# A change to a kernel

A Trainium2 kernel in raw Bass. Each change is traced through the code before it is run; then its result is given, and at the end why.

## The inputs

From the reference program:

~~~python
D_MODEL = 1024
BATCH = 1
SEQ = 512
DEPTH = 1
ATTN_HEADS = 8
ATTN_KV_HEADS = 2
ATTN_HEAD_DIM = 64
Q_PER_KV = ATTN_HEADS // ATTN_KV_HEADS
WINDOW = 128
ATTN_BLOCK = WINDOW
ATTN_WIDTH = ATTN_HEADS * ATTN_HEAD_DIM
KV_WIDTH = ATTN_KV_HEADS * ATTN_HEAD_DIM
HGRN_HEADS = 4
HGRN_KEY_DIM = 128
HGRN_VAL_DIM = 128
HGRN_WIDTH = HGRN_HEADS * HGRN_VAL_DIM
HGRN_KEY_WIDTH = HGRN_HEADS * HGRN_KEY_DIM
HGRN_CHUNK = 32
MIX_WIDTH = ATTN_WIDTH + HGRN_WIDTH
IN_SPLITS = [ATTN_WIDTH, KV_WIDTH, KV_WIDTH, HGRN_KEY_WIDTH, HGRN_KEY_WIDTH, HGRN_WIDTH, HGRN_WIDTH]
IN_WIDTH = sum(IN_SPLITS)
N_GROUPS = 4
EXPERTS_PER_GROUP = 8
N_EXPERTS = N_GROUPS * EXPERTS_PER_GROUP
TOP_K = 2
EXPERT_FF = D_MODEL // 4
NORM_EPS = 1e-6
NEG_INF = -1e30
CTX_LEN = 256
GRID_W = 64
SGU_WIDTH = 1024
SGU_GROUPS = 8
SGU_GROUP_DIM = SGU_WIDTH // SGU_GROUPS
CHUNK = 128
TINY_DIM = 64
ATTN_BLOCK_2 = 128
ROPE_BASE = 10000.0
NA_HEADS = 16
NA_HEAD_DIM = 32
NA_WIDTH = NA_HEADS * NA_HEAD_DIM
def setup_inputs(seed=0):
    out = dict(first_inputs(seed))
    for name, value in second_inputs(seed + 1).items():
        if name != "x":
            out[name + "_2"] = value
    return out
def setup_inputs(seed=0):
    import zlib
    import numpy as np
    out = dict(_drawn_inputs(seed))
    spreads = {}
    factors = {'ln1_pre': 2.955,
     'ln1_post': 3.207,
     'ln2_post': 13.303,
     'attn_out_norm': 3.31,
     'hgrn_lb': 8.0,
     'hgrn_out_norm': 3.701,
     'b_router_group': 8.0,
     'b_router_expert': 3.698,
     'b_in_2': 15.474,
     'sgu_ln_b_2': 82.647,
     'na_rpb_2': 29.793,
     'attn_sinks': 8.0,
     'ctx_2': 25.84,
     'b_ada_2': 3.023,
     'sgu_ln_g_2': 9.554,
     'sgu_b_s_2': 9.303,
     'c_ctx_2': 6.795,
     'tiny_w_o_2': 3.37,
     'b_router_2': 3.001}
    for name, (base, spread) in spreads.items():
        noise = np.random.default_rng([zlib.crc32(name.encode()), seed]).standard_normal(out[name].shape)
        drawn = base * np.exp(spread * noise) if base else spread * noise
        out[name] = __import__('jax').numpy.asarray(drawn.astype(out[name].dtype))
    for name, factor in factors.items():
        out[name] = (out[name] * factor).astype(out[name].dtype)
    return out
~~~

## The kernel

This version passes the check below. Parts that the changes do not touch are left out, as marked.

~~~python
import concourse.bass as bass
from concourse import mybir
from contextlib import ExitStack
F32 = mybir.dt.float32
F32R = mybir.dt.float32r
I32 = mybir.dt.int32
U32 = mybir.dt.uint32
ALU = mybir.AluOpType
ACT = mybir.ActivationFunctionType
AXX = mybir.AxisListType.X
EPS = 1e-6
NEG = -1e30
class Queue:
    def __init__(self, sem):
        self.sem, self.items, self.n = sem, [], 0
    def do(self, fn, *toks):
        self.n += 1
        self.items.append((fn, tuple(flat(toks)), self.sem, 1))
        return (self.sem, self.n)
    def load(self, fn, sem, *toks):
        self.items.append((fn, tuple(flat(toks)), sem, 16))
    def last(self):
        return (self.sem, self.n)
    def emit(self, eng, seen):
        for fn, toks, sem, inc in self.items:
# ... lines 26 to 30 left out
class Loop:
    def __init__(self, queues, count, limit, toks, mark, read, soft, lazy, ahead):
# ... lines 33 to 36 left out
        self.queues, self.count, self.limit, self.toks = queues, count, limit, tuple(flat(toks))
        self.index = None
        self.per = {}
        for q in queues:
            for _, _, sem, inc in q.items:
                self.per[id(sem)] = (sem, self.per.get(id(sem), (sem, 0))[1] + inc)
    def emit(self, eng, which, seen):
# ... lines 44 to 50 left out
        for _, toks, _, _ in items:
            before(toks)
        if which == 4:
            for s, _ in self.per.values():
# ... lines 55 to 58 left out
        if items:
            with eng.If(n > 0):
                with eng.Fori(0, n) as i:
                    self.index = i
                    for s, k in self.per.values():
                        if id(s) in self.soft or id(s) in self.lazy:
                            continue
                        eng.wait_ge(s, i * k + 1)
                        eng.sem_inc(self.mark, 1)
                    done = {}
                    for fn, toks, sem, inc in items:
                        for s, v in toks:
                            if id(s) in self.per and done.get(id(s), -1) < v:
                                eng.wait_ge(s, i * self.per[id(s)][1] + (v + (id(s) not in self.soft)))
                                done[id(s)] = v
# ... lines 74 to 80 left out
def flat(toks):
    for t in toks:
        if t is None:
            continue
        if isinstance(t, list):
# ... lines 86 to 90 left out
        self.ap, self.free = ap[:, :], None
class Turn:
    def __init__(self, banks):
        self.banks, self.i = banks, 0
    def next(self):
        self.i += 1
        return self.banks[(self.i - 1) % len(self.banks)]
def build(nc, a, out):
    ctx = ExitStack()
    with ctx:
# ... lines 101 to 106 left out
        PE, AC, DV, PO, SP = queues("")
        phases.append([PE, AC, DV, PO, SP])
        pe, act, dve, pool, sp = nc.tensor, nc.scalar, nc.vector, nc.gpsimd, nc.sync
        def snap():
            return [q.last() for q in (PE, AC, DV, PO) if q.n]
# ... lines 112 to 114 left out
        psum = [Bank(ctx.enter_context(nc.psum_tensor(f"ps{i}", [128, 512], F32))) for i in range(8)]
        top = [0]
        def mem(n, at=None):
            if at is None:
                at = top[0]
                top[0] += n
            assert at + n <= ARENA
            return A[:, at:at + n]
        def tensor_at(name, n, dt, word):
            return nc.alloc_sbuf_tensor_at(name, [128, n], dt, offset=A_AT + 4 * word)[:, :]
        def cut(ap, k):
            return ap.rearrange("p (a b) -> p a b", a=k)
        NS = 6
        ring = [mem(2048) for _ in range(NS)]
        ringsem = [sem(f"s_ring{i}") for i in range(NS + 6)]
        freed = [None] * (NS + 6)
        uses = [0] * (NS + 6)
        turn = list(range(NS))
        def stream(src, n=2048):
            i = turn.pop(0)
            turn.append(i)
            uses[i] += 1
            dst = ring[i][:, 0:n]
            SP.load(lambda: sp.dma_start(dst, src), ringsem[i], freed[i])
            return i, dst, (ringsem[i], 16 * uses[i])
        def widen(extra, toks):
            for i, at in enumerate(extra):
                ring[NS + i:NS + i + 1] = [A[:, at:at + 2048]]
                freed[NS + i] = toks
                turn.insert(i, NS + i)
        def group(name, pairs):
            s = sem(name)
            for dst, src in pairs:
                AC.load(lambda d=dst, r=src: act.dma_start(d, r), s)
            return (s, 16 * len(pairs))
        X = mem(4096)
        HT_AT = top[0]
        HT = mem(4096)
        ACC_AT = top[0]
        ACC = mem(4096)
        SCR_AT = top[0]
        SCR = mem(4096)
        GA = mem(1024)
        MSA = mem(1024)
        MS = [MSA[:, 512 * i:512 * i + 512] for i in range(2)]
        CW = [cut(mem(256), 8) for _ in range(2)]
# ... lines 161 to 172 left out
        MOD1 = mem(48)
# ... lines 174 to 183 left out
        ones = mem(128)
        LOW = top[0]
        x3, ht3, acc3, scr3 = (cut(v, n) for v, n in ((X, 4), (HT, 8), (ACC, 4), (SCR, 4)))
        s_x = sem("s_xin")
        SP.load(lambda: sp.dma_start(x3, a["x"].rearrange("(t p) d -> p t d", p=128)), s_x)
        t_x = (s_x, 16)
# ... lines 190 to 194 left out
        def mm(pairs, outap, toks, start=True, stop=True, check=False):
            def fn():
                for i, (l, r) in enumerate(pairs):
                    z = pe.matmul(outap, l, r, start=start and i == 0, stop=stop and i == len(pairs) - 1,
                                  skip_group_check=check)
                return z
            return PE.do(fn, *toks)
        def bc(ap, shape):
            return ap.broadcast_to(shape)
        allb = Turn(psum)
        d_c1 = AC.do(lambda: act.activation(MC1, cact1, ACT.Silu), g0)
        d_c2 = AC.do(lambda: act.activation(cut(MC2, 8), cact2, ACT.Silu), g0)
# ... lines 207 to 211 left out
        mod_of = [(a["ada1"], MOD1, bada1, 1), (a["ada2"], MOD2, bada2, 2)]
        ms_free, mod_n, mod_late = [None, None], [0], [None]
        d_mod = {}
        def mod_pair(layer, sec, half):
            src, MOD, bias, width = mod_of[layer]
            b = allb.next()
            for i in range(2):
                slot, w, t = stream(src[sec * 4 + half * 2 + i])
# ... lines 220 to 226 left out
                freed[slot] = d = PE.do(fn, t, d_cw, b.free)
            m = mod_n[0] % 2
            mod_n[0] += 1
            b.free = e = AC.do(lambda: act.activation(MS[m], b.ap, ACT.Copy), d, ms_free[m])
            mod_flush()
            def finish():
                b = allb.next()
                for c in range(4):
                    d = mm([(MS[m][:, c * 128:(c + 1) * 128], SEL[:, 0:width])], b.ap[:, c * width:(c + 1) * width],
                           [e, b.free])
                ms_free[m] = d
                c0 = sec * 8 + half * 4
                o = cut(MOD[:, c0 * width:(c0 + 4) * width], 4)
                b.free = d_mod[layer, sec] = DV.do(lambda: dve.tensor_tensor(
                    o, cut(b.ap[:, 0:4 * width], 4), bc(bias[:, c0:c0 + 4].unsqueeze(2), [128, 4, width]), ALU.add), d, g0)
# ... lines 242 to 247 left out
        def mods(n):
            for _ in range(min(n, len(mod_todo))):
                mod_pair(*mod_todo.pop(0))
        def spread(layer, sec, G, toks):
            _, MOD, _, width = mod_of[layer]
            for c in range(8):
                col = MOD[:, (sec * 8 + c) * width:(sec * 8 + c) * width + 1]
                dd = DV.do(lambda c=c, col=col: dve.tensor_scalar(G[:, c * 128:(c + 1) * 128], ident, col, None, ALU.mult),
                           d_mod[layer, sec], toks)
            for half in range(2):
                b = allb.next()
                g = G[:, half * 512:(half + 1) * 512]
                d = mm([(ones, g)], b.ap, [dd, rowsem, b.free])
                b.free = last = DV.do(lambda g=g, b=b: dve.tensor_copy(g, b.ap), d)
            return last
        def row(name, k=128):
            return a[name].partition_broadcast(k)
        def rstd(ss, r, n, width, toks):
            d = DV.do(lambda: dve.tensor_scalar(r, ss, 1.0 / width, EPS, ALU.mult, ALU.add), *toks)
            d = AC.do(lambda: act.activation(r, r, ACT.Sqrt), d)
            return DV.do(lambda: dve.reciprocal(r, r), d)
        def sumsq(views, junk, ss, toks, junktok=None):
            each = toks if len(toks) == len(views) else [toks] * len(views)
            for i, v in enumerate(views):
# ... lines 272 to 278 stand in the diff
            ds = [DV.do(lambda t=t: dve.tensor_scalar(xn[:, t, :], xv[:, t, :], r[:, t:t + 1], None, ALU.mult), d)
                  for t in range(nt)]
            for k in range(8):
                b = allb.next()
                for t in range(nt):
# ... lines 284 to 292 stand in the diff
                b = allb.next()
                for t in range(4):
                    d = PE.do(lambda k=k, t=t, b=b: pe.transpose(b.ap[:, t * 128:(t + 1) * 128], srcs(t, k), ident),
                              toks, b.free)
                if eng is AC:
                    b.free = AC.do(lambda k=k, b=b: act.activation(dst[:, k, :], b.ap, ACT.Copy), d)
                else:
                    b.free = DV.do(lambda k=k, b=b: dve.tensor_copy(dst[:, k, :], b.ap), d)
                ds.append(b.free)
            return ds
        rowsem = group("s_rows", [
            (hmask, a["hmask"]), (scanm, a["scanm"]), (sinks, row("sinks")), (wr1, a["wr1"]), (wr2, a["wr2"]),
            (br1, row("br1")), (br2, row("br2")), (iotas, a["iotas"]), (ltri, a["ltri"]), (eidx, a["eidx"]), (iota128, a["iota128"]), (rope, a["rope"]), (ones, a["ones"])])
        mods(4)
        mod_flush()
        d_m1 = d_mod[0, 1]
        def scale_cols(MOD, s, g, dst, width, j, toks):
            sc = cut(MOD, 6 * 8)[:, s * 8:(s + 1) * 8, j] if width > 1 else MOD[:, s * 8:(s + 1) * 8]
            return DV.do(lambda: dve.scalar_tensor_tensor(dst, sc, 1.0, g, ALU.add, ALU.mult), toks)
# ... lines 312 to 318 stand in the diff
        s_z = sem("s_z")
        def zero_rows(tok):
            d = PO.do(lambda: pool.memset(ZR, 0.0))
            PO.load(lambda: pool.dma_start(Y1[32:47].rearrange("a s d -> s a d"), bc(ZR[0:64, :].unsqueeze(1), [64, 15, 1024])), s_z, d, tok)
            PO.load(lambda: pool.dma_start(Y2[64:95].rearrange("a s d -> s a d"), bc(ZR.unsqueeze(1), [128, 31, 1024])), s_z, d, tok)
        t_z = (s_z, 32)
        at = LOW
        def take(n):
            nonlocal at
            v = mem(n, at)
            at += n
            return v
        QT = cut(take(2048), 4)
        KT = take(512)
        V = cut(take(512), 4)
        QH = cut(take(2048), 4)
        FH = cut(take(2048), 4)
        VH = cut(take(2048), 4)
        GH = cut(take(2048), 4)
        ALB = cut(take(2048), 8)
        PT = cut(HT[:, 2048:4096], 16)
        LBR = take(1024)
        KD = cut(take(2048), 4)
        t_alb = group("s_alb", [(ALB, a["alibi"]), (LBR[:, 0:512], row("attn_norm")), (LBR[:, 512:1024], row("hgrn_norm"))])
        win = a["win1"]
        def feat(w, j, rhs, n, b, toks):
            return mm([(w[:, k, j * 128:(j + 1) * 128], rhs[:, k, :]) for k in range(8)], b.ap[:, 0:n],
                      [toks, b.free])
        def tokm(w, lhs, t, c0, c1, o, b, toks, bias=None):
            pairs = [(lhs[:, k, t * 128:(t + 1) * 128], w[:, k, c0:c1]) for k in range(8)]
# ... lines 349 to 388 stand in the diff
        d = DV.do(lambda: dve.tensor_tensor(lbm, lb2[:, 0:4], lb2[:, 4:8], ALU.max), g0)
        d = DV.do(lambda: dve.tensor_tensor(e0, lb2[:, 0:4], lbm, ALU.subtract), d)
        d = DV.do(lambda: dve.tensor_tensor(e1, lb2[:, 4:8], lbm, ALU.subtract), d)
        d = AC.do(lambda: act.activation(sm[:, 4:12], sm[:, 4:12], ACT.Exp), d)
        d = DV.do(lambda: dve.tensor_tensor(lbm, e0, e1, ALU.add), d)
        d = DV.do(lambda: dve.reciprocal(lbm, lbm), d)
        d = DV.do(lambda: dve.tensor_tensor(lb, e0, lbm, ALU.mult), d)
        d_lb = DV.do(lambda: dve.tensor_scalar(oml, lb, -1.0, 1.0, ALU.mult, ALU.add), d)
        turn[:] = [i for i in turn if i < 3]
        LG, B3, E3 = (cut(ring[i], 4) for i in (3, 4, 5))
        ring_free = [freed[i] for i in (3, 4, 5)]
        DC = small[:, 104:168].rearrange("p (h n) -> p h n", h=4)
        dk, db, dq, dkd, dke = [], [], [], [], []
        for h in range(4):
            d = DV.do(lambda h=h: dve.tensor_scalar(FH[:, h, :], FH[:, h, :], oml[:, h:h + 1], lb[:, h:h + 1],
                                                    ALU.mult, ALU.add), d_sig, d_lb)
            dl = AC.do(lambda h=h: act.activation(LG[:, h, :], FH[:, h, :], ACT.Ln), d, ring_free)
            dk.append(DV.do(lambda h=h: dve.tensor_scalar(FH[:, h, :], FH[:, h, :], -1.0, 1.0, ALU.mult, ALU.add), dl))
        def hgrn_head(h):
            db.append(DV.do(lambda: dve.tensor_tensor_scan(B3[:, h, :], scanm, LG[:, h, :], 0.0, ALU.mult, ALU.add),
                            dk[h], rowsem, ring_free))
            d = AC.do(lambda: act.activation(E3[:, h, :], B3[:, h, :], ACT.Exp), db[h], ring_free)
            d2 = AC.do(lambda: act.activation(KD[:, h, :], B3[:, h, :], ACT.Exp, scale=-1.0), db[h])
            dq.append(DV.do(lambda: dve.tensor_tensor(QH[:, h, :], QH[:, h, :], E3[:, h, :], ALU.mult), d, d_sig))
            d3 = DV.do(lambda: dve.tensor_copy(DC[:, h, :], E3[:, h, 31:512:32]), d)
            dkd.append(DV.do(lambda: dve.tensor_tensor(KD[:, h, :], KD[:, h, :], FH[:, h, :], ALU.mult), d2))
            d = DV.do(lambda: dve.tensor_tensor(
                cut(E3[:, h, :], 16), bc(B3[:, h, 31:512:32].unsqueeze(2), [128, 16, 32]), cut(B3[:, h, :], 16),
# ... lines 417 to 439 stand in the diff
        d_at, d_pv, d_soft = [], [], []
        def att_scores(n):
            P = PP[n % 2]
            mx, ls, es, rl = st8[n % 2]
            k0 = 0 if n else 128
            kw = 256 - k0
            old = [d_at[n - 2], d_pv[n - 2]] if n >= 2 else d_proj
            for hp in range(4):
                b = allb.next()
                for hh in range(2):
                    h = 2 * hp + hh
                    g = (h // 4) * 64
                    d = mm([(QT[g:g + 64, h % 4, n * 128:(n + 1) * 128],
                             KT[g:g + 64, n * 128 - 128 + k0:n * 128 + 128])],
                           b.ap[:, hh * 256 + k0:hh * 256 + 256], [d_q, d_k, b.free])
# ... lines 455 to 459 left out
            d2 = DV.do(lambda: dve.tensor_tensor(es, sinks, mx, ALU.subtract), d)
            d = DV.do(lambda: dve.tensor_tensor(
                P[:, :, k0:256], P[:, :, k0:256], bc(mx.unsqueeze(2), [128, 8, kw]), ALU.subtract), d)
# ... lines 463 to 465 left out
        def att_out(n):
            P = PP[n % 2]
# ... lines 468 to 474 left out
            ts = []
            prev = d_pv[n - 1] if n else d_proj
            for hp in range(4):
                b = allb.next()
# ... lines 479 to 483 left out
                if n:
                    b.free = AC.do(lambda hp=hp, b=b: act.activation(PT[:, 4 * hp:4 * hp + 4, :], cut(b.ap, 4), ACT.Copy),
                                   dd, prev)
                else:
                    b.free = AC.do(lambda hp=hp, b=b: act.activation(PT[:, 4 * hp + 1:4 * hp + 4:2, :],
                                                                   cut(b.ap, 4)[:, 1:4:2, :], ACT.Copy), dd, prev)
                ts.append(b.free)
            d_at.append(dd)
            b = allb.next()
            for h in range(8):
                g = (h // 4) * 64
                d = mm([(PT[:, 2 * h + half, :], V[:, n - 1 + half, g:g + 64]) for half in halves],
                       b.ap[:, h * 64:(h + 1) * 64], [ts, d_v, b.free])
            d_pv.append(d)
            o = acc3[:, n, 0:512]
# ... lines 499 to 501 left out
        for n in range(4):
            if n < 3:
                att_scores(n + 1)
            mods(2)
            att_out(n)
        prev = d_pv[-1]
        d_ao = DV.last()
        zero_rows(d_ao)
        ssA, rA = small[:, 96:100], small[:, 100:104]
        d = sumsq([acc3[:, n, 0:512] for n in range(4)], PT.rearrange("p a b -> p (a b)")[:, 0:512], ssA, [d_ao, prev])
        d = rstd(ssA, rA, 4, 512, [d])
        for n in range(4):
            o = acc3[:, n, 0:512]
            DV.do(lambda n=n, o=o: dve.scalar_tensor_tensor(o, o, rA[:, n:n + 1], LBR[:, 0:512], ALU.mult, ALU.mult), d)
        d_attn = DV.last()
        attn_done = [d_attn, prev, AC.last()]
        KE = B3
        d_ke = []
        for t in range(4):
            b = allb.next()
# ... lines 522 to 524 left out
            b.free = AC.do(lambda t=t, b=b: act.activation(KE[:, t, :], b.ap, ACT.Copy), d)
# ... lines 526 to 531 left out
        for t in range(4):
            b = allb.next()
            for h in range(4):
                d = mm([(KD[:, h, t * 128:(t + 1) * 128], QH[:, h, t * 128:(t + 1) * 128])],
# ... lines 536 to 538 left out
        ST = [cut(LG.rearrange("p a b -> p (a b)")[:, i * 512:(i + 1) * 512], 4) for i in range(3)]
# ... lines 540 to 546 left out
        for t in range(4):
            o = ob.next()
            for h in range(4):
                d = mm([(at3[:, t, h * 128:(h + 1) * 128], VH[:, t, h * 128:(h + 1) * 128])],
                       o.ap[:, h * 128:(h + 1) * 128], [d_a, d_vh, o.free], start=(h == 0), stop=False, check=True)
            for j in range(4):
                n = 4 * t + j
                r = slice(32 * j, 32 * j + 32)
                if n < 15:
                    b = hgrn_bank.next()
                    for h in range(4):
                        d = PE.do(lambda h=h, t=t, r=r, b=b, j=j: pe.matmul(
                            b.ap[:, h * 128:(h + 1) * 128], KE[r, t, h * 128:(h + 1) * 128],
                            VH[r, t, h * 128:(h + 1) * 128], start=True, stop=True, tile_position=(32 * j, 0)),
                            d_ke, d_vh, b.free)
                if n:
                    S = ST[n % 2]
                    for h in range(4):
                        inter[n] = PE.do(lambda h=h, t=t, j=j, r=r, S=S, o=o, n=n: pe.matmul(
                            o.ap[r, h * 128:(h + 1) * 128], QH[:, h, n * 32:n * 32 + 32], S[:, h, :],
                            start=False, stop=(j == 3), skip_group_check=True, tile_position=(0, 32 * j)), d_s)
                if n < 15:
# ... lines 569 to 571 left out
                    else:
                        dd = DV.do(lambda S=S, n=n: dve.tensor_tensor(
                            tmp, S, bc(DC[:, :, n:n + 1], [128, 4, 128]), ALU.mult), d_s)
# ... lines 575 to 577 left out
            hv = acc3[:, t, 512:1024]
            o.free = d = DV.do(lambda hv=hv, o=o: dve.tensor_copy(hv, o.ap), inter[n], d_attn)
            d_hg.append(d)
        for t in range(4):
            hv = cut(acc3[:, t, 512:1024], 4)
# ... lines 583 to 586 left out
        for t in range(4):
            hv = acc3[:, t, 512:1024]
# ... lines 589 to 591 left out
            dd = DV.do(lambda t=t, hv=hv: dve.tensor_tensor(hv, hv, GH[:, t, :], ALU.mult), dd, d_gh)
        for b in psum:
            b.free = snap()
        allb = Turn(psum)
        for i in (3, 4, 5):
            turn.append(i)
            freed[i] = snap()
        mods(len(mod_todo))
# ... lines 600 to 605 left out
        def post_row(GA, name, d_ga, dst, toks):
            AC.load(lambda: act.dma_start(dst, row(name)), s_lp, toks)
            lpn[0] += 16
            return DV.do(lambda: dve.tensor_tensor(GA, GA, dst, ALU.mult), d_ga, (s_lp, lpn[0]))
        d_ga1 = post_row(GA, "ln1_post", spread(0, 2, GA, hg_done), LP, hg_done)
        mixT = transposes(lambda t, k: acc3[:, t, k * 128:(k + 1) * 128], ht3, 8, [hg_done])
        def proj_rows(src, nb, lhs, dsts, toks, fin):
            ds = []
            for i in range(nb):
                slot, w, t = stream(src[i])
                w = cut(w, 8)
                for tp in range(2):
                    b = allb.next()
                    for tt in range(2):
                        d = tokm(w, lhs, 2 * tp + tt, 0, 256, b.ap[:, tt * 256:(tt + 1) * 256], b, [t, toks])
                    b.free = fin(i, tp, b, d)
                    ds.append(b.free)
                freed[slot] = d
            return ds
        d = proj_rows(a["wout1"], 4, ht3, None, mixT, lambda i, tp, b, d: DV.do(
            lambda: dve.tensor_copy(scr3[:, 2 * tp:2 * tp + 2, i * 256:(i + 1) * 256], cut(b.ap, 2)), d, hg_done))
        def add_normed(src, GA, toks, g):
            ss, r = small[:, 0:4], small[:, 4:8]
            dd = sumsq([src[:, t, :] for t in range(4)], HT[:, 0:1024], ss, toks, snap())
            dd = rstd(ss, r, 4, 1024, [dd])
            ds = []
            for t in range(4):
                d1 = DV.do(lambda t=t: dve.scalar_tensor_tensor(src[:, t, :], src[:, t, :], r[:, t:t + 1], GA,
                                                                ALU.mult, ALU.mult), dd, g)
                ds.append(DV.do(lambda t=t: dve.tensor_tensor(x3[:, t, :], x3[:, t, :], src[:, t, :], ALU.add), d1))
            return ds
        d_x1 = add_normed(scr3, GA, d, d_ga1)
        d_ga2 = post_row(GA, "ln2_post", spread(0, 5, GA, d_x1), LP, d_x1)
        d_g = scale_cols(MOD1, 4, ln2p, G1, 1, 0, d_m1)
        d_ht = norm_T(x3, 4, scr3, G1, MOD1[:, 24:32], ht3, d_x1, [d_g])
# ... lines 641 to 643 left out
        def router(wr, n, br, dst, toks):
            b = allb.next()
            for t in range(4):
                d = mm([(ht3[:, k, t * 128:(t + 1) * 128], cut(wr, 8)[:, k, :]) for k in range(8)],
# ... lines 648 to 650 left out
        def token_major(H, name, toks):
            s = sem(name)
            for t in range(4):
                ds = []
                for half in range(2):
                    b = allb.next()
                    for c in range(4):
                        d = PE.do(lambda t=t, c=c, half=half, b=b: pe.transpose(
                            b.ap[:, c * 128:(c + 1) * 128], ht3[:, 4 * half + c, t * 128:(t + 1) * 128], ident), toks, b.free)
                    o = scr3[:, t, half * 512:(half + 1) * 512]
                    b.free = AC.do(lambda b=b, o=o: act.activation(o, b.ap, ACT.Copy), d, toks)
                    ds.append(b.free)
                SP.load(lambda t=t: sp.dma_start(H[t * 128:(t + 1) * 128, :], scr3[:, t, :]), s, ds)
# ... lines 664 to 667 left out
        at = LOW + 1024
# ... lines 669 to 685 left out
        b, d = router(wr1, 36, br1, lg, d_ht)
        b.free = d = DV.do(lambda b=b: dve.tensor_tensor(lg, cut(b.ap[:, 0:144], 4), bc(br1.unsqueeze(1), [128, 4, 36]), ALU.add),
                           d, snap())
        d2 = DV.do(lambda: dve.memset(g8, -3.0e38), snap())
        d_hs = token_major(H1, "s_hr1", [d_ht])
# ... lines 691 to 697 left out
        d = DV.do(lambda: dve.tensor_tensor(g8[:, :, 0:4], lg[:, :, 0:4], bc(gx[:, :, 0:1], [128, 4, 4]), ALU.subtract), d2)
# ... lines 699 to 702 left out
        for g in range(4):
            dst = es8 if g == 0 else w1o
            d = DV.do(lambda g=g, dst=dst: dve.tensor_tensor(dst, lg[:, :, 4 + 8 * g:12 + 8 * g],
# ... lines 706 to 712 left out
        d = DV.do(lambda: dve.tensor_tensor(ez, e8, bc(e8[:, :, 0:1], [128, 4, 8]), ALU.subtract), d2)
# ... lines 714 to 721 left out
        for k in range(2):
            dst = we if k == 0 else w1o
            d = DV.do(lambda k=k, dst=dst: dve.tensor_tensor(dst, bc(iotas.unsqueeze(1), [128, 4, 8]),
# ... lines 725 to 729 left out
            d = DV.do(lambda k=k, dst=dst: dve.tensor_tensor(dst, dst, bc(ew[:, :, k:k + 1], [128, 4, 8]), ALU.mult), d)
# ... lines 731 to 738 left out
        def moe(experts, toks, HID, between):
# ... lines 740 to 743 left out
            first = True
            for e, (sg, su, sd, wcol, d_w) in enumerate(experts):
                sl_g, wg, tg = stream(sg)
                sl_u, wu, tu = stream(su)
                sl_d, wd, td = stream(sd)
# ... lines 749 to 751 left out
                for j in range(2):
                    b1, b2 = bg.next(), bg.next()
                    d1 = feat(wg, j, ht3, 512, b1, [tg, toks])
                    d2 = feat(wu, j, ht3, 512, b2, [tu])
                    b1.free = ds = AC.do(lambda j=j, hid=hid, b1=b1: act.activation(hid[:, j, :], b1.ap, ACT.Silu),
                                         d1, hfree[e % 2])
                    b2.free = dd = DV.do(lambda j=j, hid=hid, b2=b2: dve.tensor_tensor(hid[:, j, :], hid[:, j, :], b2.ap, ALU.mult),
                                         d2, ds)
                    dh.append(dd)
                freed[sl_g], freed[sl_u] = d1, d2
                between()
                for t in range(4):
                    for half in range(2):
                        b = bd.next()
                        d = mm([(hid[:, k, t * 128:(t + 1) * 128], wd[:, k, half * 512:(half + 1) * 512]) for k in range(2)],
                               b.ap, [td, dh, b.free])
                        o = acc3[:, t, half * 512:(half + 1) * 512]
                        if first:
                            b.free = DV.do(lambda o=o, b=b: dve.tensor_copy(o, b.ap), d, toks)
                        elif wcol is None:
                            b.free = DV.do(lambda o=o, b=b: dve.tensor_tensor(o, b.ap, o, ALU.add), d, DV.last())
                        else:
                            b.free = DV.do(lambda o=o, b=b, w=wcol(t): dve.scalar_tensor_tensor(
                                o, b.ap, w, o, ALU.mult, ALU.add), d, d_w, DV.last())
                freed[sl_d] = d
                hfree[e % 2] = d
                first = False
# ... lines 779 to 781 left out
        at = LOW + 2600
        XB = [take(1024) for _ in range(2)]
        HB = [take(256) for _ in range(2)]
        TB = [take(256) for _ in range(2)]
        YB = [take(1024) for _ in range(2)]
        DSP = take(1800)
        XG = [mem(1024, LOW + 13200 + 1024 * i) for i in range(3)] + [mem(1024, SCR_AT + 2048 + 1024 * i) for i in range(2)]
        NX = len(XG)
        IDX = [mem(1, LOW + 16288 + i).bitcast(I32) for i in range(NX)]
        PB = tensor_at("pb", 1024, F32R, LOW + 16384)
        PB = [cut(PB[:, 512 * i:512 * i + 512], 4) for i in range(2)]
        CB_ = [mem(1024, SCR_AT + 1024 * i) for i in range(4)]
        def dispatch(E, B, Mk, Wd, K, toks):
# ... lines 795 to 800 left out
            b = allb.next()
            for t in range(4):
                d = mm([(ones, Mk[:, u, :]) for u in range(t)] + [(ltri, Mk[:, t, :])], b.ap[:, t * E:(t + 1) * E],
                       [toks, rowsem, b.free])
            d = mm([(ones, Mk[:, t, :]) for t in range(4)], b.ap[:, 4 * E:5 * E], [])
# ... lines 806 to 814 left out
            def rest(bank):
# ... lines 816 to 820 left out
                d_ce = d = DV.do(lambda: dve.tensor_tensor_scan(ce, ones[:, 0:E], nb, 0.0, ALU.mult, ALU.add), d)
                d = DV.do(lambda: dve.tensor_tensor(aa, ce, nb, ALU.subtract), d)
                d = DV.do(lambda: dve.tensor_tensor(aa, aa, eidx[:, 0:E], ALU.subtract), d)
                d_a = DV.do(lambda: dve.tensor_scalar(aa, aa, float(E - 1), None, ALU.add), d)
                G = cut(tk(4 * E), 4)
                d = DV.do(lambda: dve.tensor_scalar(G, pos, float(B), None, ALU.is_ge), d1)
                d = DV.do(lambda: dve.tensor_tensor(G, G, bc(aa.unsqueeze(1), [128, 4, E]), ALU.mult), d, d_a)
                d = DV.do(lambda: dve.tensor_tensor(G, G, bc(eidx[:, 0:E].unsqueeze(1), [128, 4, E]), ALU.add), d)
                d = DV.do(lambda: dve.scalar_tensor_tensor(G, G, float(B), pos, ALU.mult, ALU.add), d)
                d = DV.do(lambda: dve.scalar_tensor_tensor(G, G, 1.0, Mk, ALU.add, ALU.mult), d)
                d = DV.do(lambda: dve.tensor_scalar(G, G, -1.0, None, ALU.add), d)
# ... lines 832 to 835 left out
                for t in range(4):
                    d1 = DV.do(lambda t=t: dve.max(g8[:, t, :], G[:, t, :]), d)
# ... lines 838 to 841 left out
                b2 = bank
                d = PE.do(lambda: pe.transpose(b2.ap[0:1, 0:128], oe, ident), d, b2.free)
                b2.free = d3 = DV.do(lambda: dve.tensor_scalar(tab[0:1, :], b2.ap[0:1, 0:128], float(E - 1), None, ALU.min), d)
                d4 = DV.do(lambda: dve.tensor_copy(nov[0:1, :], ce[0:1, E - 1:E]), d_ce)
                o["tab"], o["nov"], o["d_tab"] = tab, nov, [d3, d4]
                for t in range(4):
                    for k in range(K):
                        DV.do(lambda t=t, k=k: dve.scalar_tensor_tensor(
                            junk, G[:, t, :], g8[:, t, k:k + 1], Wd[:, t, :], ALU.is_equal, ALU.mult,
                            accum_out=w8[:, t, k:k + 1]), d1, DV.last())
# ... lines 852 to 857 left out
        def number(P, I, bank, toks, free):
            d = mm([(P[:, t, :], TID[:, t, :]) for t in range(4)], bank.ap[:, 0:2], [toks, bank.free])
            bank.free = e = DV.do(lambda: dve.tensor_scalar(I, bank.ap[:, 0:1], 1024.0, None, ALU.add), d, free)
            return d, e
        def turn_rows(G, X, banks, toks, free):
            ds = []
            for i in range(2):
                b = banks.next()
                for c in range(4):
                    k = 4 * i + c
                    d = PE.do(lambda k=k, c=c, b=b: pe.transpose(b.ap[:, c * 128:(c + 1) * 128],
                                                                 G[:, k * 128:(k + 1) * 128], ident), toks, b.free)
                if i:
                    b.free = DV.do(lambda i=i, b=b: dve.tensor_copy(X[:, i * 512:(i + 1) * 512], b.ap), d, free)
                else:
                    b.free = AC.do(lambda i=i, b=b: act.activation(X[:, i * 512:(i + 1) * 512], b.ap, ACT.Copy), d, free)
                ds.append(b.free)
            return d, ds
        def gate_up(B, X, w, toks, H, bank, free):
            if B == 128:
                d = []
                for q in range(2):
                    d.append(mm([(X[:, k, :], w(k)) for k in range(4 * q, 4 * q + 4)], bank.ap, [toks[q], bank.free],
# ... lines 881 to 967 left out
        def experts(tag, E, B, D, H, gu, dn, Yd, toks):
# ... lines 969 to 981 left out
            def stage_number(u):
                P, I, G = PB[u % 2], IDX[u % NX], XG[u % NX]
# ... lines 984 to 996 left out
            def stage_gate(e):
# ... lines 998 to 1000 left out
                X = cut(XB[e // per % 2], 8)[:, :, B * (e % per):B * (e % per) + B]
# ... lines 1002 to 1051 left out
        def further(tag, E, B, K, O, D, Hd, gu, dn, Yd, toks):
            nonlocal PE, AC, DV, PO, SP
            s_w, s_yl, s_xl = [sem(f"s_w{tag}{i}") for i in range(3)], sem(f"s_yl{tag}"), sem(f"s_xl{tag}")
            P, X, H, T, Y = PB[0], XB[0], HB[0], TB[0], YB[0]
# ... lines 1056 to 1058 left out
            def load(n, at):
# ... lines 1060 to 1062 left out
                src = (gu[bass.ds(e, 1), 0], gu[bass.ds(e, 1), 1], dn[bass.ds(e, 1)])[n]
                src = src.rearrange("a p n -> (a p) n")
                return sp.dma_start((w0, w1, w2)[n], src)
            gs, S, S2 = D["gs"], D["s1"], D["s2"]
# ... lines 1067 to 1076 left out
            def fetch(d, toks):
                _, d = number(P, IDX[0], psum[2], d, toks)
# ... lines 1079 to 1090 left out
            X = cut(X, 8)[:, :, 0:B]
            c0, c1 = cut(w0, 4), cut(w1, 4)
            d_g, d_h = gate_up(B, X, lambda k: (c0 if k < 4 else c1)[:, k % 4, :], [[(s_w[0], 16), d_x[0]], [(s_w[1], 16), d_x[1]]],
                             H, psum[3], None)
            fetch(d_p, d)
            _, d_t = turn_hidden(B, H, T, psum[5], d_h, None)
# ... lines 1097 to 1099 left out
            for n in range(len(y_out(B, Y, Yd[0]))):
                def put(n=n):
                    dst = Yd[bass.ds(loop[0].index + E, 1)].rearrange("a s d -> (a s) d")
# ... lines 1103 to 1114 left out
        def combine(tag, K, D, Yd, first, d_w):
            rows = Yd.rearrange("a s d -> (a s) d")
            s_c = [sem(f"s_c{tag}{i}") for i in range(4)]
            last = [None] * 4
# ... lines 1119 to 1141 left out
        allb = Turn(psum)
# ... lines 1143 to 1145 left out
        allb = Turn(psum)
        two = snap()
        at = LOW
        m2 = MOD2.rearrange("p (s j) -> p s j", j=2)
        G2, G2c, S2c, S2 = take(8), take(8), take(8), take(8)
        d_g = scale_cols(MOD2, 1, nmix, G2, 2, 0, d_m2)
# ... lines 1152 to 1156 left out
        HC = cut(take(2048), 8)
        TT_AT = at
        TT = cut(take(768), 4)
# ... lines 1160 to 1164 left out
        d_ht = norm_T(x3, 4, scr3, G2, S2, ht3, d_x, [d_g, d_s0])
# ... lines 1166 to 1177 left out
        after = snap()
        for dst, src in late:
            AC.load(lambda d=dst, r=src: act.dma_start(d, r), s_l2, after)
        t_l2 = (s_l2, 16 * len(late))
        win = a["win2"]
        for i in range(4):
            slot, w, t = stream(win[4 + i])
            w = cut(w, 8)
            for tp in range(2):
                b = allb.next()
                for tt in range(2):
                    d = tokm(w, ht3, 2 * tp + tt, 0, 256, b.ap[:, tt * 256:(tt + 1) * 256], b, [t, t_l2, rowsem, d_ht],
# ... lines 1190 to 1193 left out
        d_vg = AC.last()
        slot, w, t = stream(win[8][:, 0:1536], 1536)
        w = cut(w, 8)
        b2 = []
        for tp in range(2):
# ... lines 1199 to 1205 left out
        b.free = d_tkc = AC.do(lambda b=b: act.activation(TKC[0:64, :], b.ap[0:64, 0:256], ACT.Identity, bias=binc[0:64, 45:46]), d)
        b = allb.next()
        for tt in range(2):
            d = tokm(w, HC, tt, 128, 192, b.ap[:, tt * 64:(tt + 1) * 64], b, [t_l2], BIN[0:1, 1152:1216])
        b.free = d_tvc = DV.do(lambda b=b: dve.tensor_copy(TTC, cut(b.ap[:, 0:128], 2)), d)
        freed[slot] = d
# ... lines 1212 to 1214 left out
        PBUF = [take(768) for _ in range(3)]
# ... lines 1216 to 1221 left out
        for q in range(2):
            xv = TT[:, :, 64 * q:64 * q + 64].rearrange("p t (a s i) -> p t a s i", a=2, s=2)
# ... lines 1224 to 1248 left out
        for i in range(4):
            slot, w, t = stream(win[i])
# ... lines 1251 to 1276 left out
        def attn(items):
# ... lines 1278 to 1286 left out
            for i in range(N + 2):
                if i < N:
                    l, rl_, rc, scale, bias, _, _, _, toks, _ = items[i]
                    P = PBUF[i % 3]
                    st = stat[i % 3]
                    b1, b2 = sb.next(), sb.next()
# ... lines 1293 to 1307 left out
                if 1 <= i <= N:
                    k = i - 1
                    P = PBUF[k % 3]
                    T = PTB[k % 2]
                    b1, b2 = tb.next(), tb.next()
# ... lines 1313 to 1321 left out
                if i >= 2:
                    k = i - 2
                    _, _, _, _, _, v, wd, o, toks, done = items[k]
                    T = PTB[k % 2]
                    st, ds_ = rec[k]
# ... lines 1327 to 1341 left out
        allb = Turn(psum)
# ... lines 1343 to 1346 left out
        b.free = d_to = DV.do(lambda b=b: dve.tensor_copy(TQ[0:64, :], b.ap[0:64, :]), dd)
        d_oa = []
        for g in range(8):
            b = allb.next()
            mm([(ones[0:1, :], bc(BSR[0:1, g * 128:(g + 1) * 128].unsqueeze(1), [1, 4, 128]))], cut(b.ap, 4),
               [t_l2, rowsem, b.free], stop=False, check=True)
# ... lines 1353 to 1359 left out
        NQ = cut(ACC[:, 0:2048], 4)
        NK = cut(ACC[:, 2048:4096], 4)
# ... lines 1362 to 1365 left out
        for i in range(4):
            slot, w, t = stream(win[9 + i])
            w = cut(w, 8)
            for j in range(2):
                c = (2 * i + j) % 4
                dst = NQ if i < 2 else NK
# ... lines 1372 to 1384 left out
        for i in range(2):
            slot, w, t = stream(win[13 + i])
            w = cut(w, 8)
            for tp in range(3):
                src = ht3 if tp < 2 else HC
# ... lines 1390 to 1398 left out
        NB = [JUNK, BSR, GA, MSA]
# ... lines 1400 to 1416 left out
        def na_scores(i):
# ... lines 1418 to 1421 left out
            P, st = PBUF[i % 3], stat[i % 3]
            b1, b2 = sb.next(), sb.next()
# ... lines 1424 to 1427 left out
            bias = NB[r][:, (7 - 2 * t) * 64:(7 - 2 * t) * 64 + 512]
# ... lines 1429 to 1436 left out
        def na_scale(i):
            P, st = PBUF[i % 3], stat[i % 3]
            d = DV.do(lambda: dve.reciprocal(st[:, 3:4], st[:, 2:3]), f[i].e)
            f[i].p = DV.do(lambda: dve.tensor_scalar(P, P, st[:, 3:4], None, ALU.mult), d)
        def na_turn(i):
            P, T = PBUF[i % 3], PT8[i % 8]
            b1, b2 = tb.next(), tb.next()
# ... lines 1444 to 1480 left out
        allb = Turn(psum)
# ... lines 1482 to 1485 left out
        for i in range(4):
# ... lines 1487 to 1491 left out
            for j in range(2):
                c = 2 * i + j
                js = slice(j * 128, (j + 1) * 128)
                b3, b4, b1, b2 = (allb.next() for _ in range(4))
# ... lines 1496 to 1519 left out
        d_g = scale_cols(MOD2, 4, nffn, G2, 2, 0, d_m2)
        d_s0 = DV.do(lambda: dve.tensor_copy(S2, m2[:, 24:32, 0]), d_m2)
        d_ht = norm_T(x3, 4, scr3, G2, S2, ht3, [d_x, snap()], [d_g, d_s0])
        fence = snap()
        at = LOW + 64
# ... lines 1525 to 1529 left out
        b.free = d = AC.do(lambda b=b: act.activation(sc, cut(b.ap[:, 0:256], 4), ACT.Sigmoid), d, fence)
# ... lines 1531 to 1545 left out
        allb = Turn(psum)
# ... lines 1547 to 1574 left out
        def _(eng):
            run(eng, 0)
        @block.scalar
        def _(eng):
            run(eng, 1)
        @block.vector
        def _(eng):
            run(eng, 2)
        @block.gpsimd
        def _(eng):
            run(eng, 3)
        @block.sync
        def _(eng):
            run(eng, 4)
            eng.wait_ge(s_out, 64)
def _lay(i):
# ... lines 1591 to 1599 left out
    def experts(w, k):
        e, _, n = w.shape
# ... lines 1602 to 1625 left out
    tt = np.arange(512)
# ... lines 1627 to 1700 left out
~~~

## The check

Each version is built for the chip and then run in the instruction-level simulator with its race detector on. The run must end, and the outputs must be finite and agree with the reference within bounds. A version can fail by a data race, a semaphore race, a deadlock, NaN or inf, wrong values, a read of memory that it has not written, or a refusal by the build. The simulator fills memory that was never written with NaN and refuses most reads of bytes that still belong to an earlier tile. The race detector takes semaphore waits and drains, with what follows from them, as order. Queue order serves between TensorE's matmuls and transposes, except in the row-tile case below; on another engine it does not order a compute instruction's write after an earlier compute instruction's read, whatever the distance. It also counts as data races, when nothing orders them, two engines on one PSUM bank and 32-partition quadrant, reads included; two matmuls from different row tiles of one tiling mode into one bank and quadrant; and two Pool instructions in which different Q7 cores both read or both write the same 16 partitions, the cores being counted from each operand's start partition. A wait on an engine's compute instruction covers its earlier compute instructions. Most reads of SBUF or PSUM bytes last written under another tensor's name are refused, padding included.

## Change 1, to the kernel above

~~~diff
--- before.py
+++ after.py
@@ -272,7 +272,7 @@
                 d = AC.do(lambda v=v, i=i: act.activation(junk, v, ACT.Square, accum_out=ss[:, i:i + 1]),
                           each[i], junktok, AC.last() if i else None)
             return d
-        def norm_T(xv, nt, xn, G, S, dst, toks, ttoks):
+        def norm_T(xv, nt, xn, G, S, dst, toks, ttoks, lo=None):
             ss, r = small[:, 0:nt], small[:, 4:4 + nt]
             d = sumsq([xv[:, t, :] for t in range(nt)], xn[:, 0, :], ss, toks)
             d = rstd(ss, r, nt, 1024, [d])
@@ -284,9 +284,75 @@
                     d = PE.do(lambda k=k, t=t, b=b: pe.transpose(b.ap[:, t * 128:(t + 1) * 128],
                                                                xn[:, t, k * 128:(k + 1) * 128], ident),
                               ds, b.free, g0)
-                b.free = d = DV.do(lambda k=k, b=b: dve.tensor_scalar(
-                    dst[:, k, :], b.ap[:, 0:nt * 128], G[:, k:k + 1], S[:, k:k + 1], ALU.mult, ALU.add), d, ttoks)
+                if lo is None:
+                    b.free = d = DV.do(lambda k=k, b=b: dve.tensor_scalar(
+                        dst[:, k, :], b.ap[:, 0:nt * 128], G[:, k:k + 1], S[:, k:k + 1], ALU.mult, ALU.add), d, ttoks)
+                    continue
+                full = GA[:, k % 2 * 512:k % 2 * 512 + 512]
+                b.free = d = DV.do(lambda k=k, b=b, full=full: dve.tensor_scalar(
+                    full, b.ap, G[:, k:k + 1], S[:, k:k + 1], ALU.mult, ALU.add), d, ttoks, DV.last())
+                h = AC.do(lambda k=k, full=full: act.activation(dst[k], full, ACT.Copy), d)
+                d = DV.do(lambda k=k, full=full: dve.tensor_tensor(lo[k], full, dst[k].bitcast(F32), ALU.subtract), d, h)
             return d
+        def split_halves(tag, at):
+            return [(tensor_at(f"wh{tag}{q}", 1024, F32R, at + 2048 * q), tensor_at(f"wl{tag}{q}", 1024, F32R, at + 2048 * q + 1024))
+                    for q in range(2)]
+        def split_run(jobs, W, free, toks):
+            free = [free, free]
+            info = [None] * len(jobs)
+            def split(i, q):
+                src, n, _, _ = jobs[i]
+                if q == 0:
+                    info[i] = [stream(src, n), []]
+                (slot, w, t), done = info[i]
+                hi, lo = (v[:, 0:n // 2] for v in W[q])
+                part = w[:, q * (n // 2):(q + 1) * (n // 2)]
+                d = AC.do(lambda: act.activation(hi, part, ACT.Copy), t, free[q])
+                d = DV.do(lambda: dve.tensor_tensor(lo, part, hi.bitcast(F32), ALU.subtract), d, t)
+                done.append(d)
+            for q in range(2):
+                split(0, q)
+            for i, (src, n, mmq, end) in enumerate(jobs):
+                (slot, w, t), done = info[i]
+                for q in range(2):
+                    free[q] = mmq(q, cut(W[q][0][:, 0:n // 2], 4), cut(W[q][1][:, 0:n // 2], 4), [done[q], toks])
+                    if i + 1 < len(jobs):
+                        split(i + 1, q)
+                freed[slot] = [done[1], end(cut(w, 8), t, free[1])]
+            return free
+        def mm3(q, st, mv, outap, toks, extra=None):
+            pairs = []
+            for k in range(4):
+                (sh, sl), (mh, ml) = st(k), mv(k)
+                pairs += [(sh, mh), (sh, ml), (sl, mh)]
+            d = mm(pairs, outap, toks, start=q == 0, stop=q == 1 and extra is None, check=True)
+            return mm([extra], outap, [], start=False, stop=True, check=True) if extra is not None and q == 1 else d
+        def feat3(js, H):
+            banks = {}
+            def mmq(q, wh, wl, toks):
+                if q == 0:
+                    for j in js:
+                        banks[j] = allb.next()
+                for j in js:
+                    c = slice(j * 128, (j + 1) * 128)
+                    d = mm3(q, lambda k: (wh[:, k, c], wl[:, k, c]), lambda k: (H[0][4 * q + k], H[1][4 * q + k]),
+                            banks[j].ap, [toks, banks[j].free])
+                return d
+            return mmq, banks
+        def tokm3(c0, c1, H, bias=None):
+            banks = {}
+            n = c1 - c0
+            def mmq(q, wh, wl, toks):
+                if q == 0:
+                    for tp in range(2):
+                        banks[tp] = allb.next()
+                for t in range(4):
+                    b = banks[t // 2]
+                    ts = slice(t * 128, (t + 1) * 128)
+                    d = mm3(q, lambda k: (H[0][4 * q + k][:, ts], H[1][4 * q + k][:, ts]), lambda k: (wh[:, k, c0:c1], wl[:, k, c0:c1]),
+                            b.ap[:, t % 2 * n:(t % 2 + 1) * n], [toks, b.free], None if bias is None else (ones[0:1, :], bias))
+                return d
+            return mmq, banks
         def transposes(srcs, dst, n, toks, eng=AC):
             ds = []
             for k in range(n):
@@ -312,7 +378,9 @@
         G1 = mem(8)
         d_g = scale_cols(MOD1, 1, ln1p, G1, 1, 0, d_m1)
         LOW = top[0] = (top[0] + 15) // 16 * 16
-        d_ht = norm_T(x3, 4, acc3, G1, MOD1[:, 0:8], ht3, [t_x], [d_g])
+        HP1 = [[tensor_at(f"h1{n}{k}", 512, F32R, o + 512 * k) for k in range(8)] for n, o in (("hi", HT_AT), ("lo", ACC_AT))]
+        d_ht = norm_T(x3, 4, scr3, G1, MOD1[:, 0:8], HP1[0], [t_x], [d_g], HP1[1])
+        W1S = split_halves("a", SCR_AT)
         Y1 = nc.dram_tensor("y_rows1", (32 + 15, 64, 1024), F32, kind="Internal").ap()
         Y2 = nc.dram_tensor("y_rows2", (64 + 31, 128, 1024), F32, kind="Internal").ap()
         ZR = mem(1024, LOW + 16384)
@@ -349,40 +417,45 @@
             if bias is not None:
                 pairs.append((ones[0:1, :], bias))
             return mm(pairs, o, [toks, b.free])
-        d_q, d_f, d_qh = [], [], []
-        for i in range(2):
-            slot, w, t = stream(win[i])
-            w = cut(w, 8)
-            for j in range(2):
-                b = allb.next()
-                d = feat(w, j, ht3, 512, b, [t, d_ht])
-                b.free = AC.do(lambda i=i, j=j, b=b: act.activation(QT[:, 2 * i + j, :], b.ap, ACT.Copy), d)
-                d_q.append(b.free)
-            freed[slot] = d
-            mods(1)
-        slot, w, t = stream(win[2])
-        w = cut(w, 8)
-        b = allb.next()
-        d = feat(w, 0, ht3, 512, b, [t, d_ht])
-        b.free = d_k = AC.do(lambda b=b: act.activation(KT, b.ap, ACT.Copy), d)
-        b = allb.next()
-        for tt in range(4):
-            d = tokm(w, ht3, tt, 128, 256, b.ap[:, tt * 128:(tt + 1) * 128], b, [t])
-        freed[slot] = d
-        b.free = d_v = DV.do(lambda b=b: dve.tensor_copy(V, cut(b.ap, 4)), d)
-        mods(1)
-        for i in range(4):
-            slot, w, t = stream(win[3 + i])
-            w = cut(w, 8)
-            for j in range(2):
-                b = allb.next()
-                d = feat(w, j, ht3, 512, b, [t])
-                if i < 2:
-                    b.free = AC.do(lambda i=i, j=j, b=b: act.activation(QH[:, 2 * i + j, :], b.ap, ACT.Silu), d)
-                else:
-                    b.free = AC.do(lambda i=i, j=j, b=b: act.activation(FH[:, 2 * i + j - 4, :], b.ap, ACT.Sigmoid), d)
-            freed[slot] = d
-            mods(1)
+        d_q, jobs = [], []
+        def job_q(i):
+            mmq, banks = feat3((0, 1), HP1)
+            def end(w, t, d):
+                for j in range(2):
+                    b = banks[j]
+                    b.free = AC.do(lambda b=b, j=j: act.activation(QT[:, 2 * i + j, :], b.ap, ACT.Copy), d)
+                    d_q.append(b.free)
+                mods(1)
+            return (win[i], 2048, mmq, end)
+        d_kv = {}
+        def job_kv():
+            fk, bk = feat3((0,), HP1)
+            fv, bv = tokm3(128, 256, HP1)
+            def mmq(q, wh, wl, toks):
+                fk(q, wh, wl, toks)
+                return fv(q, wh, wl, toks)
+            def end(w, t, d):
+                b = bk[0]
+                b.free = d_kv["k"] = AC.do(lambda: act.activation(KT, b.ap, ACT.Copy), d)
+                for tp in range(2):
+                    b2 = bv[tp]
+                    b2.free = d_kv["v"] = DV.do(lambda tp=tp, b2=b2: dve.tensor_copy(V[:, 2 * tp:2 * tp + 2, :], cut(b2.ap[:, 0:256], 2)), d)
+                mods(1)
+            return (win[2], 2048, mmq, end)
+        def job_gate(i):
+            mmq, banks = feat3((0, 1), HP1)
+            def end(w, t, d):
+                for j in range(2):
+                    b = banks[j]
+                    if i < 2:
+                        b.free = AC.do(lambda b=b, j=j: act.activation(QH[:, 2 * i + j, :], b.ap, ACT.Silu), d)
+                    else:
+                        b.free = AC.do(lambda b=b, j=j: act.activation(FH[:, 2 * i + j - 4, :], b.ap, ACT.Sigmoid), d)
+                mods(1)
+            return (win[3 + i], 2048, mmq, end)
+        jobs = [job_q(0), job_q(1), job_kv()] + [job_gate(i) for i in range(4)]
+        w_free = split_run(jobs, W1S, d_ht, d_ht)
+        d_k, d_v = d_kv["k"], d_kv["v"]
         d_sig = AC.last()
         sm = small[:, 16:64]
         lbm, e0, e1, lb, oml = (sm[:, 4 * i:4 * i + 4] for i in range(5))
@@ -417,23 +490,23 @@
                 ALU.subtract), dq[h], d3)
             d = AC.do(lambda: act.activation(E3[:, h, :], E3[:, h, :], ACT.Exp), d)
             dke.append(DV.do(lambda: dve.tensor_tensor(E3[:, h, :], E3[:, h, :], FH[:, h, :], ALU.mult), d))
-        for i in range(4):
-            slot, w, t = stream(win[7 + i])
-            w = cut(w, 8)
-            for tp in range(2):
-                b = allb.next()
-                for tt in range(2):
-                    d = tokm(w, ht3, 2 * tp + tt, 0, 256, b.ap[:, tt * 256:(tt + 1) * 256], b, [t])
+        d_vg = {}
+        def job_vg(i):
+            mmq, banks = tokm3(0, 256, HP1)
+            def end(w, t, d):
                 c = (i % 2) * 256
-                if i < 2:
-                    b.free = d_vh = DV.do(lambda tp=tp, c=c, b=b: dve.tensor_copy(
-                        VH[:, 2 * tp:2 * tp + 2, c:c + 256], cut(b.ap, 2)), d)
-                else:
-                    b.free = d_gh = AC.do(lambda tp=tp, c=c, b=b: act.activation(
-                        GH[:, 2 * tp:2 * tp + 2, c:c + 256], cut(b.ap, 2), ACT.Silu), d)
-            freed[slot] = d
-            hgrn_head(i)
-            mods(1)
+                for tp in range(2):
+                    b = banks[tp]
+                    if i < 2:
+                        b.free = d_vg["v"] = DV.do(lambda b=b, tp=tp: dve.tensor_copy(VH[:, 2 * tp:2 * tp + 2, c:c + 256], cut(b.ap, 2)), d)
+                    else:
+                        b.free = d_vg["g"] = AC.do(lambda b=b, tp=tp: act.activation(
+                            GH[:, 2 * tp:2 * tp + 2, c:c + 256], cut(b.ap, 2), ACT.Silu), d)
+                hgrn_head(i)
+                mods(1)
+            return (win[7 + i], 2048, mmq, end)
+        d = split_run([job_vg(i) for i in range(4)], W1S, w_free, d_ht)
+        d_vh, d_gh = d_vg["v"], d_vg["g"]
         d_proj = d
         st8 = [[small[:, o + 8 * i:o + 8 * i + 8] for i in range(4)] for o in (64, 200)]
         PP = [cut(SCR[:, 0:2048], 8), cut(SCR[:, 2048:4096], 8)]
~~~

### Trace

1. The diff, hunk by hunk.
   - `norm_T` gains `lo`. With it, each chunk goes through GA halves into `dst[k]` and `lo[k]`.
   - New helpers: `split_halves`, `split_run`, `mm3`, `feat3`, `tokm3`. They touch ring slots, `freed`, and banks from `allb`.
   - The first `norm_T` call uses scr3 as `xn`, and HP1 (F32R tensors of 512 words at HT_AT and ACC_AT). W1S covers 4 × 1024 words from SCR_AT.
   - The q, k, v, qh and f projections become seven jobs in one `split_run`, with `mods(1)` inside each `end`.
   - The VH/GH projections become four jobs in a second `split_run`, with `hgrn_head(i)` and `mods(1)` inside `end`.

2. `norm_T` with `lo`. Can the write of `full` for k=2 hit the half that ScalarE still reads for k=0? The write waits on `DV.last()`, which is the subtract of k=1. The subtract of k=0 waited on its `h`, the ScalarE read of that half. Waits on VectorE cover earlier VectorE work, so the chain is closed. `dst[k].bitcast(F32)` is read after `h` under the same tensor. `lo[k]` is read by PE after d_ht, the last subtract.

3. SCR reuse. `split_run(jobs, W1S, d_ht, d_ht)` gives `free[q]` = d_ht for the first ScalarE write of `hi`. d_ht follows the k=7 transposes, and those are the last readers of scr3. `lo` comes after `hi` through d. In later jobs `free[q]` is the PE token of that half. The second run receives `w_free`, a list of two tokens, and [w_free, w_free] flattens properly. Attention's PP in SCR waits on d_proj, the final PE tokens. This closes.

4. HT and ACC. PT lies in HT[:, 2048:4096], and its first ScalarE writes carry `prev = d_proj`. ACC is written as `acc3[:, n, 0:512]` after the attention matmuls. The lines that write `o` in `att_out` are left out, but they consume matmuls that PE completes after the projections. No fault is established there.

5. Banks in feat3. Each j takes a whole bank with 512 columns. q=0 starts the group and q=1 continues it. Between the halves only `split(i + 1, q)` is issued, and it takes no bank. `mods(1)` comes after the evacuations set `b.free`. This closes.

6. Banks in tokm3. t=0 and t=1 share `banks[0]`, at columns 0..n and n..2n. Do the two groups disturb each other? The order is q=0 t=0 (start=True on its first matmul), q=0 t=1 (start=True), q=1 t=0 (start=False), q=1 t=1. The Trainium skill's PSUM page says a first_mm matmul clears the written-bits of the whole 2 KiB bank over the quadrants it writes. The start of t=1 therefore clears the bits of t=0. The first matmul of t=0 at q=1 then finds clear bits and overwrites the sum of k=0..3. The same happens for t=2 against t=3. `check=True` skips the group check, so that check is silent. V, VH and GH lose half the contraction in every even token tile: finite wrong values, certain on every schedule.

7. Ring slots, first run. `stream` pops from `turn` and waits on `freed[i]` as it stands when the code is traced. `mods(4)` makes 8 streams (2 per pair), leaving slot 2 next. Job 0 takes slot 2 and job 1 slot 3. `end(0)` runs `mods(1)` on 4 and 5, and then `freed[2]` is set. Job 2 takes 0, and `end(1)` uses 1 and 2, with `freed[2]` already set. Middle trip: job 4 takes 0, whose `freed` was set after `end(2)`. Last trip: job 6 takes 0, `end(5)` uses 1 and 2, and `end(6)` uses 3 and 4. With six slots a job's slot never comes back before its `freed` is written. This closes.

8. Ring slots, second run. `turn[:] = [i for i in turn if i < 3]` leaves 0, 1, 2. Job 0 streams into slot 0, waiting on job 6's `freed[0]`. At i=0, `split(1, 0)` streams job 1 into slot 1. `end(0)` then runs before `freed[slot]` is assigned, because `freed[slot] = [done[1], end(...)]` evaluates `end` first. Inside it `mods(1)` streams twice, into slot 2 and then slot 0. Is the second load of slot 0 held for job 0's reads?
   - Its token is still the `freed[0]` left by job 6, which the job 0 load already waited on.
   - The other sync-queue waits at this point are the old tokens of slots 1 and 2, from mod matmuls of the first run. None covers `split(0, q)`.
   - So the load of slot 0 is ordered neither after the ScalarE and VectorE reads of `part` for job 0, nor after completion of the first load. The Trainium skill's DMA page says two DMAs on one queue are not ordered and that only the completion semaphore gives order.
   The removed loop set `freed[slot] = d` before `mods(1)`, so it did not have this.

9. Does `mods(1)` really stream there? The list `mod_todo` is in left-out lines. Mods before this point number 4 + 7 = 11, and MOD1 and MOD2 have six sections of two halves each. The code later still calls `mods(2)` four times and then `mods(len(mod_todo))`. Even with an empty list the next trips matter. With mods present, `turn` stands at 1 after `end(0)`. At i=1, `split(2, 0)` streams job 2 into slot 1, which is job 1's own slot, with `freed[1]` not yet set for it. That is a second unordered overwrite. In addition, after `end(0)` the assignment to `freed[0]` replaces the mod pair's PE token with job 0's older one.

10. Semaphore side of the same place. Both loads of slot 0 add 16 to `ringsem[0]`, and job 0's wait of 16 × uses could be filled by increments of the second load. That is a semaphore race from the same cause. The two loads write the same bytes of `ring[0]` with no wait between them, so the data conflict arises as soon as the second load runs.

11. Legality. HP1 and W1S are F32R on both operands, the outputs are at most 512 fp32 columns, and job_vg moves 256 columns. `extra` stays None, so no F32 pair is mixed in. Nothing points to a refusal.

12. Weighing. Two faults are established: the ring overwrite, met in the second `split_run` by the detector on unordered accesses, and the cleared written-bits, which would show only when outputs are compared. The race comes first. It is expected as a data race on ring slot 0 (then slot 1), with the semaphore race on `ringsem[0]` as the nearest alternative and wrong values behind both.

Verdict before the run: it fails with a data race (chance of passing: 2 in 100).

### Result

The version failed with a data race.

~~~text
RaceCondition: Single-core race (core 0)
WRITE(arena_49) without proper synchronization with prior op WRITE(arena_49) that updates s_ring0 to 96, but this WRITE only waited on s_ring0 >= 80. Both are SDMA packets (numbered per (queue, engine) ring, over the whole run, in the order their producers registered them): prior is packets on HWDGE queue of SP (qSPDynamicHW) engines 0,1,2,3,4,5,6,7,8,9,10,11,12,13,14,15 (#30 on engine 0); current is packets on HWDGE queue of SP (qSPDynamicHW) engines 0,1,2,3,4,5,6,7,8,9,10,11,12,13,14,15 (#33 on engine 0): same ring (engine 0), but no packet from #30 up to (not including) #33 carries DMB or W [cut]
Prior Instruction I-18206 :  SP DMACopy wait:S[s_dve]>=50 out=[dt.float32@arena_49_set:[[53000, 128], [1, 2048]]] in=[dt.float32@in_win1_set+1835008:[[2048, 128], [1, 2048]]] queue=qSPDynamicHW mode=Copy oob_is_err=True cce_op=AluOpType.bypass single_packet=False ant_dge_precooked=True  update:S[s_ring0]+=16
Current Instruction I-18211 :  SP DMACopy out=[dt.float32@arena_49_set:[[53000, 128], [1, 2048]]] in=[dt.float32@in_ada1_set+6029312:[[2048, 128], [1, 2048]]] queue=qSPDynamicHW mode=Copy oob_is_err=True cce_op=AluOpType.bypass single_packet=False ant_dge_precooked=True  update:S[s_ring0]+=16
~~~

## Trying a fix

Steps 8 to 10 found it: I-18206 loads win[7] (1835008 = 7 × 262144) into slot 0, I-18211 loads ada1[23] there, with s_ring0 only known at 80, not 96. Step 9's slot 1 has the same slip. Step 6's cleared bits in `tokm3` are mended too.

~~~diff
--- before.py
+++ after.py
@@ -311,4 +311,6 @@
                 d = DV.do(lambda: dve.tensor_tensor(lo, part, hi.bitcast(F32), ALU.subtract), d, t)
                 done.append(d)
+                if q:
+                    freed[slot] = d
             for q in range(2):
                 split(0, q)
@@ -319,12 +321,12 @@
                     if i + 1 < len(jobs):
                         split(i + 1, q)
-                freed[slot] = [done[1], end(cut(w, 8), t, free[1])]
+                end(cut(w, 8), t, free[1])
             return free
-        def mm3(q, st, mv, outap, toks, extra=None):
+        def mm3(q, st, mv, outap, toks, extra=None, first=True):
             pairs = []
             for k in range(4):
                 (sh, sl), (mh, ml) = st(k), mv(k)
                 pairs += [(sh, mh), (sh, ml), (sl, mh)]
-            d = mm(pairs, outap, toks, start=q == 0, stop=q == 1 and extra is None, check=True)
+            d = mm(pairs, outap, toks, start=first and q == 0, stop=q == 1 and extra is None, check=True)
             return mm([extra], outap, [], start=False, stop=True, check=True) if extra is not None and q == 1 else d
         def feat3(js, H):
@@ -351,5 +353,5 @@
                     ts = slice(t * 128, (t + 1) * 128)
                     d = mm3(q, lambda k: (H[0][4 * q + k][:, ts], H[1][4 * q + k][:, ts]), lambda k: (wh[:, k, c0:c1], wl[:, k, c0:c1]),
-                            b.ap[:, t % 2 * n:(t % 2 + 1) * n], [toks, b.free], None if bias is None else (ones[0:1, :], bias))
+                            b.ap[:, t % 2 * n:(t % 2 + 1) * n], [toks, b.free], None if bias is None else (ones[0:1, :], bias), t % 2 == 0)
                 return d
             return mmq, banks
~~~

The subtract of the second half follows every read of the slot, and its token is stored before `split(i + 1, 0)` or `mods(1)` can stream there; nothing overwrites a mod pair's token afterwards. One start per shared bank leaves clear bits for the odd tile, so both sums survive. Every new wait names work traced earlier, so no deadlock arises. The remaining risk is in left-out lines that use HT, ACC or SCR, and in the numerical bounds. Chance of passing: 84 in 100.

The patched version passed the check.

The pass confirms that the two mends together leave no race or value error that the check finds; the patched version was not run on a chip. It cures the fault: the release token is stored in `split` before a later call can reach the slot. It keeps the split products and both callbacks, and `end` still returns nothing that is used. Neither the mend of the token nor that of the start flag was run alone, so neither is proven by itself.

## Why change 1 failed

The rule for the ring is from the Trainium skill's DMA page: a queue does not order a DMA's write after an earlier DMA's write, so that order has to come from a wait that rests on the earlier DMA's completion semaphore. The change ran `end`, with `mods(1)` in it, before it set `freed[slot]`, on a ring cut to three slots. Before the change, `freed[slot] = d` stood ahead of `mods(1)`, so a reload waited on the matmuls that had read the slot. A chip would be harmed too: `win[7]` could be overwritten before it is split, or the two loads could mix.

The second fault has its rule on the PSUM page: a matmul with the start flag clears written-bits over the whole bank and the quadrants that it writes. Before the change each tile's group ran to its end before its neighbour started, so nothing was left to be added when the bits were cleared.

The trace in hindsight. Steps 7 and 8 decided it, and the message confirms the slot, the missing wait and the two loads. Step 9 is false in "Even with an empty list the next trips matter": without mods the jobs take 0, 1, 2, 0, and job 3 streams at i=2, after `freed[0]` was set at i=0. Its slot 1 overwrite holds only with mods. Step 9 rested on the left-out `mod_todo`; `ada1` block 23 in the message settles that a twelfth pair streams there. The slot 1 overwrite and step 10's semaphore race were not run separately; the patched version has neither. Step 6's cleared written-bits are a second true fault by the PSUM page, never shown by a run of its own; the patched version lacks it, since only the even tile of a bank starts with the flag. Step 4 leaned on left-out lines, and the pass found nothing against it.

To carry over. When a change moves ring-buffer loads into a callback, list the slot order by hand and check that each slot's release token is recorded before any later call can stream into that slot, above all where the ring has been cut to fewer slots.
